# Semaphore accounting of the expert-output store loop: ACT, PE and GpSimd waits on s_y and s_yd

A Trainium2 kernel in raw Bass, reviewed for correctness before it was run.

## The reference

~~~python
import math
import jax, jax.numpy as jnp
from jax import lax
import numpy as np
D_MODEL = 1024
BATCH = 1
SEQ = 256
DEPTH = 2
CTX_LEN = 256
GRID_W = 64
W_A = D_MODEL // 4
A_GROUPS = 4
A_CHUNK = 128
W_B = D_MODEL // 4
CONV_W = 3
HEAD_DIM = 64
W_C = D_MODEL // 2
N_HEADS = W_C // HEAD_DIM
N_KV = 2
WINDOW = 128
BLOCK = 128
MIX_WIDTH = W_A + W_B + W_C
ROPE_BASE = 10000.0
QUARTER = HEAD_DIM // 4
ATTN_SCALE = HEAD_DIM ** -0.5
EPS = 1e-6
SPLITS = (W_A, 2 * W_A, 2 * W_A + W_B, 2 * W_A + 2 * W_B, 2 * W_A + 3 * W_B,
          2 * W_A + 3 * W_B + W_C, 2 * W_A + 3 * W_B + W_C + N_KV * HEAD_DIM)
KV_START = 2 * W_A + 3 * W_B + W_C
IN_COLS = KV_START + 2 * N_KV * HEAD_DIM
N_EXPERTS = 16
N_GROUPS = 4
EXPERTS_PER_GROUP = N_EXPERTS // N_GROUPS
TOP_K = 2
D_EXPERT = 512
kernel_name = "hybrid_parallel_mixer_diffusion_trunk"
def rms_norm(x, g):
    xf = x.astype(jnp.float32)
    y = xf * lax.rsqrt(jnp.mean(xf * xf, axis=-1, keepdims=True) + EPS)
    return (y * g.astype(jnp.float32)).astype(x.dtype)
def modulation(cvec, w_mod, b_mod):
    m = (jax.nn.silu(cvec) @ w_mod + b_mod)[:, None, :]
    return jnp.split(m, 6, axis=-1)
def axial_rope_tables(n, dtype):
    rows = n // GRID_W
    row = jnp.repeat(jnp.arange(rows, dtype=jnp.float32), GRID_W)
    col = jnp.tile(jnp.arange(GRID_W, dtype=jnp.float32), rows)
    inv = ROPE_BASE ** (-jnp.arange(QUARTER, dtype=jnp.float32) / QUARTER)
    ang = jnp.stack([row[:, None] * inv, col[:, None] * inv], axis=1)
    ang = ang[:, None]
    return jnp.cos(ang).astype(dtype), jnp.sin(ang).astype(dtype)
def apply_axial_rope(t, cos, sin):
    tr = t.reshape(t.shape[:-1] + (2, 2, QUARTER))
    t1, t2 = tr[..., 0, :], tr[..., 1, :]
    o1 = t1 * cos - t2 * sin
    o2 = t2 * cos + t1 * sin
    return jnp.stack([o1, o2], axis=-2).reshape(t.shape)
def chunk_gmlp(u, v, g_v, w_s, b_s):
    b_, n, _ = u.shape
    u = jax.nn.gelu(u)
    v = rms_norm(jax.nn.gelu(v), g_v)
    v = v.reshape(b_, n // A_CHUNK, A_CHUNK, A_GROUPS, W_A // A_GROUPS)
    s = jnp.einsum('hpq,bcqhd->bcphd', w_s, v) + b_s.T[None, None, :, :, None]
    return u * s.reshape(b_, n, W_A)
def short_gated_conv(bg, cg, h, w_conv):
    z = cg * h
    n = z.shape[1]
    zp = jnp.pad(z, ((0, 0), (1, 1), (0, 0)))
    y = zp[:, :n] * w_conv[0] + zp[:, 1:n + 1] * w_conv[1] + zp[:, 2:] * w_conv[2]
    return bg * y
def context_attention(q, k, v, sink):
    b_, L = q.shape[:2]
    g = N_HEADS // N_KV
    qg = q.reshape(b_, L, N_KV, g, HEAD_DIM)
    s = jnp.einsum('bqkgd,bskd->bkgqs', qg, k, preferred_element_type=jnp.float32) * ATTN_SCALE
    s_sink = jnp.broadcast_to(sink.astype(jnp.float32).reshape(1, N_KV, g, 1, 1), s.shape[:-1] + (1,))
    p = jax.nn.softmax(jnp.concatenate([s, s_sink], axis=-1), axis=-1)[..., :L].astype(v.dtype)
    o = jnp.einsum('bkgqs,bskd->bqkgd', p, v)
    return o.reshape(b_, L, N_HEADS * HEAD_DIM)
def window_attention(q, k, v, k_ctx, v_ctx, sink):
    b_, n = q.shape[:2]
    nb = n // BLOCK
    g = N_HEADS // N_KV
    L = k_ctx.shape[1]
    nl = 3 * BLOCK
    qb = q.reshape(b_, nb, BLOCK, N_KV, g, HEAD_DIM)
    def band(t):
        tp = jnp.pad(t.reshape(b_, nb, BLOCK, N_KV, HEAD_DIM), ((0, 0), (1, 1), (0, 0), (0, 0), (0, 0)))
        return jnp.concatenate([tp[:, :-2], tp[:, 1:-1], tp[:, 2:]], axis=2)
    kb, vb = band(k), band(v)
    s_loc = jnp.einsum('bnqkgd,bnskd->bnkgqs', qb, kb, preferred_element_type=jnp.float32) * ATTN_SCALE
    blk = jnp.arange(nb)[:, None, None]
    qpos = blk * BLOCK + jnp.arange(BLOCK)[None, :, None]
    kpos = (blk - 1) * BLOCK + jnp.arange(nl)[None, None, :]
    valid = (jnp.abs(qpos - kpos) <= WINDOW) & (kpos >= 0) & (kpos < n)
    s_loc = jnp.where(valid[None, :, None, None], s_loc, -jnp.inf)
    s_ctx = jnp.einsum('bnqkgd,bskd->bnkgqs', qb, k_ctx, preferred_element_type=jnp.float32) * ATTN_SCALE
    s_sink = jnp.broadcast_to(sink.astype(jnp.float32).reshape(1, 1, N_KV, g, 1, 1), s_ctx.shape[:-1] + (1,))
    p = jax.nn.softmax(jnp.concatenate([s_loc, s_ctx, s_sink], axis=-1), axis=-1).astype(v.dtype)
    o = (jnp.einsum('bnkgqs,bnskd->bnqkgd', p[..., :nl], vb)
         + jnp.einsum('bnkgqs,bskd->bnqkgd', p[..., nl:nl + L], v_ctx))
    return o.reshape(b_, n, N_HEADS * HEAD_DIM)
def grouped_moe(h, router_w, router_b, w_gate, w_up, w_down):
    n = h.shape[0]
    scores = jax.nn.sigmoid(jnp.einsum('nd,de->ne', h, router_w, preferred_element_type=jnp.float32))
    sel = (scores + router_b.astype(jnp.float32)).reshape(n, N_GROUPS, EXPERTS_PER_GROUP)
    group_score = jnp.sum(lax.top_k(sel, TOP_K)[0], axis=-1)
    best_group = jnp.argmax(group_score, axis=-1)
    in_group = jnp.take_along_axis(sel, best_group[:, None, None], axis=1)[:, 0]
    _, top_idx = lax.top_k(in_group, TOP_K)
    expert_idx = best_group[:, None] * EXPERTS_PER_GROUP + top_idx
    w = jnp.take_along_axis(scores, expert_idx, axis=-1)
    w = w / jnp.sum(w, axis=-1, keepdims=True)
    gates = jnp.sum(jax.nn.one_hot(expert_idx, N_EXPERTS, dtype=jnp.float32) * w[..., None], axis=1).astype(h.dtype)
    out = jnp.zeros_like(h)
    for e in range(N_EXPERTS):
        a = jax.nn.silu(h @ w_gate[e]) * (h @ w_up[e])
        out = out + gates[:, e:e + 1] * (a @ w_down[e])
    return out
def trunk_layer(x, xc, mod_x, mod_c, norm1_g, norm2_g, w_in, gmlp_g, w_s, b_s, conv_w, sink,
                w_out, router_w, router_b, w_gate, w_up, w_down, cos, sin, ctx_out):
    b_, n, d = x.shape
    L = xc.shape[1]
    sh1, sc1, g1, sh2, sc2, g2 = mod_x
    csh1, csc1, cg1, csh2, csc2, cg2 = mod_c
    hx = rms_norm(x, norm1_g) * (1 + sc1) + sh1
    hc = rms_norm(xc, norm1_g) * (1 + csc1) + csh1
    ux, vx, bx, cx, zx, qx, kx, vvx = jnp.split(hx @ w_in, SPLITS, axis=-1)
    qx = apply_axial_rope(qx.reshape(b_, n, N_HEADS, HEAD_DIM), cos, sin)
    kx = apply_axial_rope(kx.reshape(b_, n, N_KV, HEAD_DIM), cos, sin)
    vvx = vvx.reshape(b_, n, N_KV, HEAD_DIM)
    if ctx_out:
        uc, vc, bc, cc, zc, qc, kc, vvc = jnp.split(hc @ w_in, SPLITS, axis=-1)
    else:
        kc, vvc = jnp.split(hc @ w_in[:, KV_START:], 2, axis=-1)
    kc = kc.reshape(b_, L, N_KV, HEAD_DIM)
    vvc = vvc.reshape(b_, L, N_KV, HEAD_DIM)
    mix_x = jnp.concatenate([
        chunk_gmlp(ux, vx, gmlp_g, w_s, b_s),
        short_gated_conv(bx, cx, zx, conv_w),
        window_attention(qx, kx, vvx, kc, vvc, sink)], axis=-1) @ w_out
    x = x + g1 * mix_x
    if ctx_out:
        mix_c = jnp.concatenate([
            chunk_gmlp(uc, vc, gmlp_g, w_s, b_s),
            short_gated_conv(bc, cc, zc, conv_w),
            context_attention(qc.reshape(b_, L, N_HEADS, HEAD_DIM), kc, vvc, sink)], axis=-1) @ w_out
        xc = xc + cg1 * mix_c
    h2x = rms_norm(x, norm2_g) * (1 + sc2) + sh2
    if ctx_out:
        h2c = rms_norm(xc, norm2_g) * (1 + csc2) + csh2
        tokens = jnp.concatenate([h2x.reshape(-1, d), h2c.reshape(-1, d)], axis=0)
        y = grouped_moe(tokens, router_w, router_b, w_gate, w_up, w_down)
        x = x + g2 * y[:b_ * n].reshape(b_, n, d)
        xc = xc + cg2 * y[b_ * n:].reshape(b_, L, d)
    else:
        y = grouped_moe(h2x.reshape(-1, d), router_w, router_b, w_gate, w_up, w_down)
        x = x + g2 * y.reshape(b_, n, d)
    return x, xc
def setup_inputs(seed: int = 0) -> dict:
    key = jax.random.key(seed)
    ks = jax.random.split(key, 24)
    f32 = jnp.float32
    def nrm(k, shape, s):
        return jax.random.normal(k, shape, f32) * s
    return {
        "x": nrm(ks[0], (BATCH, SEQ, D_MODEL), 1.0),
        "c": nrm(ks[1], (BATCH, D_MODEL), 1.0),
        "ctx": nrm(ks[2], (BATCH, CTX_LEN, D_MODEL), 1.0),
        "c_ctx": nrm(ks[3], (D_MODEL,), 1.0),
        "w_mod": nrm(ks[4], (DEPTH, D_MODEL, 6 * D_MODEL), 0.5 * D_MODEL ** -0.5),
        "b_mod": nrm(ks[5], (DEPTH, 6 * D_MODEL), 0.02),
        "norm1_g": 1.0 + nrm(ks[6], (DEPTH, D_MODEL), 0.02),
        "norm2_g": 1.0 + nrm(ks[7], (DEPTH, D_MODEL), 0.02),
        "w_in": nrm(ks[8], (DEPTH, D_MODEL, IN_COLS), D_MODEL ** -0.5),
        "gmlp_g": 1.0 + nrm(ks[9], (DEPTH, W_A), 0.02),
        "w_s": nrm(ks[10], (DEPTH, A_GROUPS, A_CHUNK, A_CHUNK), A_CHUNK ** -0.5),
        "b_s": nrm(ks[11], (DEPTH, A_GROUPS, A_CHUNK), 0.02),
        "conv_w": nrm(ks[12], (DEPTH, CONV_W, W_B), CONV_W ** -0.5),
        "attn_sink": nrm(ks[13], (DEPTH, N_HEADS), 0.5),
        "w_out": nrm(ks[14], (DEPTH, MIX_WIDTH, D_MODEL), MIX_WIDTH ** -0.5),
        "router_w": nrm(ks[15], (D_MODEL, N_EXPERTS), D_MODEL ** -0.5),
        "router_b": nrm(ks[16], (N_EXPERTS,), 0.01),
        "w_gate": nrm(ks[17], (DEPTH, N_EXPERTS, D_MODEL, D_EXPERT), D_MODEL ** -0.5),
        "w_up": nrm(ks[18], (DEPTH, N_EXPERTS, D_MODEL, D_EXPERT), D_MODEL ** -0.5),
        "w_down": nrm(ks[19], (DEPTH, N_EXPERTS, D_EXPERT, D_MODEL), D_EXPERT ** -0.5),
        "final_g": 1.0 + nrm(ks[20], (D_MODEL,), 0.02),
    }
def reference(x, c, ctx, c_ctx, w_mod, b_mod, norm1_g, norm2_g, w_in, gmlp_g, w_s, b_s, conv_w,
              attn_sink, w_out, router_w, router_b, w_gate, w_up, w_down, final_g):
    n = x.shape[1]
    cos, sin = axial_rope_tables(n, x.dtype)
    xc = ctx
    for layer in range(DEPTH):
        mod_x = modulation(c, w_mod[layer], b_mod[layer])
        mod_c = modulation(c_ctx[None], w_mod[layer], b_mod[layer])
        x, xc = trunk_layer(x, xc, mod_x, mod_c, norm1_g[layer], norm2_g[layer], w_in[layer],
                            gmlp_g[layer], w_s[layer], b_s[layer], conv_w[layer], attn_sink[layer],
                            w_out[layer], router_w, router_b, w_gate[layer], w_up[layer], w_down[layer],
                            cos, sin, layer < DEPTH - 1)
    return rms_norm(x, final_g)
_drawn_inputs = setup_inputs
def setup_inputs(seed=0):
    import zlib
    import numpy as np
    out = dict(_drawn_inputs(seed))
    spreads = {}
    factors = {'gmlp_g': 6.049, 'b_s': 8.0, 'attn_sink': 21.756, 'final_g': 8.779}
    for name, (base, spread) in spreads.items():
        noise = np.random.default_rng([zlib.crc32(name.encode()), seed]).standard_normal(out[name].shape)
        drawn = base * np.exp(spread * noise) if base else spread * noise
        out[name] = __import__('jax').numpy.asarray(drawn.astype(out[name].dtype))
    for name, factor in factors.items():
        out[name] = (out[name] * factor).astype(out[name].dtype)
    return out
~~~

## The kernel before

This version passed the check below.

Parts that the change does not touch are left out, as marked.

~~~python
from contextlib import ExitStack
import numpy as np
import concourse.bass as bass
from concourse import mybir
F32 = mybir.dt.float32
I32 = mybir.dt.int32
U32 = mybir.dt.uint32
ALU = mybir.AluOpType
ACT = mybir.ActivationFunctionType
AX = mybir.AxisListType.X
P = 128
EPS = 1e-6
GRID_W = 64
ROPE_BASE = 10000.0
SLOTS = 64
RING = 3
MASKED = -1e30
C_ID, C_COS, C_SIN, C_MASK, C_IOTA = 0, 128, 256, 384, 640
N_CONST = 672
R_BEFORE, R_ONES, R_PREFIX = 0, 128, 256
def shape_constants(head_dim):
    quarter = head_dim // 4
# ... lines 23 to 29 left out
    consts = np.concatenate([
        np.eye(P), cos2[0], cos2[1], sin2[0], sin2[1],
        np.where(j > i, MASKED, 0.0), np.where(i > j, MASKED, 0.0),
        np.tile(np.arange(32), (P, 1)),
    ], axis=1).astype(np.float32)
    return consts
def router_constants(n_experts):
    i, j = np.arange(P)[:, None], np.arange(P)[None, :]
    before = (np.arange(n_experts)[None, :] < np.arange(n_experts + 1)[:, None]).reshape(1, -1)
    return np.concatenate([i < j, np.ones((P, P)), np.tile(before, (P, 1))], axis=1).astype(np.float32)
class Stage:
    def __init__(self, sem, total):
        self.sem, self.total = sem, total
    def at(self, layer, n):
        return layer * self.total + n
class Tally:
    def __init__(self, eng, sem):
# ... lines 47 to 53 left out
def hybrid_trunk(nc, x, c, ctx, c_ctx, w_mod, b_mod, norm1_g, norm2_g, w_in, gmlp_g, w_s, b_s,
                 conv_w, attn_sink, w_out, router_w, router_b, w_gate, w_up, w_down, final_g,
                 consts, rconsts, out):
    DEPTH, D, _ = w_mod.shape
    KD = D // P
    W_A = gmlp_g.shape[1]
    A_GROUPS = w_s.shape[1]
    NH = attn_sink.shape[1]
    HD = 64
    NKV = 2
    W_C = NH * HD
    W_B = conv_w.shape[2]
    COL_U, COL_V, COL_B, COL_C, COL_Z = 0, W_A, 2 * W_A, 2 * W_A + W_B, 2 * W_A + 2 * W_B
    COL_Q = 2 * W_A + 3 * W_B
    COL_K = COL_Q + W_C
    IN_COLS = w_in.shape[2]
    KV2 = IN_COLS - COL_K
    SCALE = HD ** -0.5
    NE = w_gate.shape[1]
    FE = w_gate.shape[3]
    KF = FE // P
    NX, NALL = 2, 4
    MODW = 6 * D
    NTILE = 2 * NALL * P // SLOTS + NE
    NG = 3
    NT = [NALL if l < DEPTH - 1 else NX for l in range(DEPTH)]
    es = ExitStack()
    with es:
        def sb(name, shape, dt=F32):
            return es.enter_context(nc.sbuf_tensor(name, shape, dt))
        def sem(name):
            return es.enter_context(nc.semaphore(name))
        def lsem(name):
            return [sem(f"{name}_{l}") for l in range(DEPTH)]
        mod_d = nc.dram_tensor("mod_rows", [DEPTH, 2, MODW], F32).ap()
        hsort = nc.dram_tensor("h_by_expert", [NTILE * SLOTS, D], F32).ap()
        ysort = nc.dram_tensor("y_by_expert", [NTILE * SLOTS, D], F32).ap()
        SLOT = 2 * KD * FE + KF * D
# ... lines 92 to 157 left out
        QW = W_C + 256
# ... lines 159 to 173 left out
        pb = [es.enter_context(nc.psum_tensor(f"bank{i}", [P, 512], F32)) for i in range(8)]
# ... lines 175 to 196 left out
        GROUPS = ['q', 'kv', 'v', 'c', 'z', 'b', 'u']
# ... lines 198 to 251 left out
        s_d = lsem('s_down')
        s_y = lsem('s_y')
        s_yd = lsem('s_ystored')
        s_g2 = Stage(sem("s_g2"), 32)
        s_yg = [Stage(sem(f's_ygather_{i}'), 64) for i in range(2)]
# ... lines 257 to 286 left out
        MTC = {}
# ... lines 288 to 291 left out
        N_ROWS = 110
# ... lines 293 to 366 left out
                    sp.dma_start(work(l, 2048 * s + 1024, 1024), mod_part(l, s, 3)).then_inc(s_a2.sem, 16)
                sp.wait_ge(s_gp.sem, s_gp.at(l, 2))
                sp.dma_start(vbuf[:, :], norm2_g[l].partition_broadcast(P)).then_inc(s_a2.sem, 16)
                sp.wait_ge(s_qtp.sem, s_qtp.at(l, NALL))
                sp.dma_start(work(l, 9216, 528), rconsts).then_inc(s_rc.sem, 16)
                sp.wait_ge(s_op.sem, s_op.at(l, 2 * NT[l]))
                load_expert(l, 1, l + 1)
                sp.wait_ge(s_h2.sem, s_h2.at(l, NT[l]))
                for s in range(NT[l] // 2):
                    sp.dma_start(vbuf[:, :] if s == 0 else ybuf[:, :], mod_part(l, s, 5)).then_inc(s_g2.sem, 16)
                sp.wait_ge(s_pos.sem, s_pos.at(l, 1))
                load_expert(l, 2, l + 2)
                with sp.Fori(0, (NE - 1) // RING - 1) as i:
                    for j in range(RING):
                        first = sp.value_load(tab[l][0:1, bass.ds(i * RING + (j + 1), 1)], min_val=0, max_val=NTILE)
                        sp.wait_ge(s_d[l], first)
                        load_expert(l, i * RING + (RING + j), l + j)
                first = sp.value_load(tab[l][0:1, NE - 3:NE - 2], min_val=0, max_val=NTILE)
                sp.wait_ge(s_d[l], first)
                load_expert(l, NE - 1, NE - 1 + l)
                if l == DEPTH - 1:
                    sp.wait_ge(s_scat.sem, s_scat.at(l, 32 * NT[l]))
                    sp.dma_start(qtbuf[:, 0:D], final_g.partition_broadcast(P)).then_inc(s_fg, 16)
            for t in range(NX):
                sp.wait_ge(s_fin, t + 1)
                sp.dma_start(out[0, t * P:(t + 1) * P, :], hr(DEPTH - 1, t)).then_inc(s_out, 16)
            sp.wait_ge(s_out, 16 * NX)
        @block.gpsimd
        def _(pool):
            nc.gpsimd.memset(work(0, 9984, 256), 0.0).then_inc(s_sctz, 1)
            def mod_rows(l):
                for g in range(NG):
                    if g:
                        pool.wait_ge(s_mr.sem, s_mr.at(l, g))
                    if l == 1 and g == 0:
                        pool.wait_ge(s_conv.sem, s_conv.at(0, 1))
                    for j in range(4):
                        n0 = (4 * g + j) * 512
                        pool.dma_start(bm(0)[32 * j:32 * j + 32, :], b_mod[l, n0:n0 + 512].partition_broadcast(32)).then_inc(s_bm.sem, 16)
                    pool.wait_ge(s_mr.sem, s_mr.at(l, g + 1))
                    for s in range(2):
                        pool.dma_start(mod_d[l, s, 2048 * g:2048 * g + 2048].rearrange("(j n) -> j n", j=4),
                                       mr(0)[s:P:32, :]).then_inc(s_modw.sem, 16)
            pl = Tally(pool, s_pl)
            def inv_root(dst, src, n):
                pl.link(nc.gpsimd.tensor_scalar(dst, src, 1.0 / n, EPS, ALU.mult, ALU.add))
                return nc.gpsimd.tensor_tensor(dst, dst, half, ALU.pow)
            half = st[:, 5, NALL:NALL + 1]
            pl.link(nc.gpsimd.memset(half, -0.5))
            mod_rows(0)
            for l in range(DEPTH):
                if l > 0:
                    pool.wait_ge(s_comb.sem, s_comb.at(l - 1, NT[l - 1]))
                nc.gpsimd.memset(qtbuf[:, 2048:4096], 0.0).then_inc(s_kz.sem, 1)
                if l == 0:
                    pool.wait_ge(s_kz.sem, s_kz.at(0, 1))
                    zero = qtbuf[64:128, 2048:3072]
                    for n in range(NTILE):
                        pool.dma_start(hsort[n * SLOTS:(n + 1) * SLOTS, :], zero).then_inc(s_hz, 16)
                        pool.dma_start(ysort[n * SLOTS:(n + 1) * SLOTS, :], zero).then_inc(s_hz, 16)
                for t in range(NALL):
                    pool.wait_ge(s_ss.sem, s_ss.at(l, t + 1))
                    inv_root(st[:, 1, t:t + 1], st[:, 0, t:t + 1], D).then_inc(s_r1.sem, 1)
                for t in range(NT[l]):
                    pool.wait_ge(s_vs.sem, s_vs.at(l, t + 1))
                    inv_root(st[:, 5, t:t + 1], st[:, 4, t:t + 1], W_A).then_inc(s_rv.sem, 1)
                if l == 0:
                    mod_rows(1)
                for t in range(NT[l]):
                    pool.wait_ge(s_ss2.sem, s_ss2.at(l, t + 1))
                    inv_root(st[:, 3, t:t + 1], st[:, 2, t:t + 1], D).then_inc(s_r2.sem, 1)
                if l == 0:
                    pool.wait_ge(s_hz, 32 * NTILE)
                pool.wait_ge(s_pos.sem, s_pos.at(l, 1))
                for t in range(NT[l]):
                    for k in range(2):
                        pool.indirect_dma_start(
                            out=hsort, out_offset=bass.IndirectOffsetOnAxis(ap=posi[:, k, t:t + 1].bitcast(U32), axis=0),
                            in_=h2[:, t, :], in_offset=None).then_inc(s_scat.sem, 16)
                pool.wait_ge(s_scat.sem, s_scat.at(l, 32 * NT[l]))
                pool.dma_start(hrow, hsort[0:SLOTS, :]).then_inc(s_hrow[l], 16)
                total = pool.value_load(tab[l][0:1, NE:NE + 1], min_val=NE, max_val=NTILE - 1)
                with pool.Fori(0, total) as T:
                    pool.wait_ge(s_hTp[l], T + 1)
                    pool.dma_start(hrow, hsort[bass.ds((T + 1) * SLOTS, SLOTS), :]).then_inc(s_hrow[l], 16)
                pool.wait_ge(s_hrow[l], total * 16 + 16)
                pool.wait_ge(s_yd[l], total * 32)
                pool.sem_inc(s_pool_passed, 1)
                for t in range(NT[l]):
                    if t >= 2:
                        pool.wait_ge(s_comb.sem, s_comb.at(l, t - 1))
                    for k in range(2):
                        pool.indirect_dma_start(
                            out=ybuf2(t, k), out_offset=None, in_=ysort,
                            in_offset=bass.IndirectOffsetOnAxis(ap=posi[:, k, t:t + 1].bitcast(U32), axis=0)).then_inc(s_yg[t % 2].sem, 16)
            for t in range(NX):
                pool.wait_ge(s_ssf, t + 1)
                inv_root(st[:, 1, t:t + 1], st[:, 0, t:t + 1], D).then_inc(s_rf, 1)
        @block.scalar
        def _(act):
            ac = Tally(act, s_ac)
            act.wait_ge(s_sctz, 1)
            act.wait_ge(s_ctp, 1)
            nc.scalar.activation(sct[:, :, 0:2], pb[0][:, 0:16].rearrange("p (s k) -> p k s", s=2), ACT.Silu).then_inc(s_sct, 1)
            for l in range(DEPTH):
                if l > 0:
                    act.wait_ge(s_comb.sem, s_comb.at(l - 1, NT[l - 1]))
                for t in range(NALL):
                    if l == 0:
                        if t in (0, NX):
                            act.wait_ge(s_x[t // NX], 16)
                    if t >= 2:
                        act.wait_ge(s_ta.sem, s_ta.at(l, 2 * (t - 1)))
                    if l == 0 and t == 0:
                        act.wait_ge(s_modpe.sem, s_modpe.at(0, 1))
                    nc.scalar.activation(hr(l, t % 2), xres[:, t, :], ACT.Square, accum_out=st[:, 0, t:t + 1]).then_inc(s_ss.sem, 1)
                    if t == 1:
                        act.wait_ge(s_mt.sem, s_mt.at(l, 1))
                    if t >= 1:
                        norm1_evac(nc, act, l, t - 1, s_ta, s_tA, pb, ht(l), a1t, mt, MTC, NX)
                norm1_evac(nc, act, l, NALL - 1, s_ta, s_tA, pb, ht(l), a1t, mt, MTC, NX)
                for n, (kind, i, eng) in enumerate(proj_jobs(l)):
                    if eng != "A":
                        continue
                    act.wait_ge(s_pj.sem, s_pj.at(l, n + 1))
                    bank = pb[n % 4]
                    N = NT[l] * P
                    if kind == "q":
                        ins = nc.scalar.copy(qk[:, i, 0:W_C], bank[:, :])
                    elif kind == "v":
                        ins = nc.scalar.activation(vt[:, i, :], bank[:, 0:W_A], ACT.Gelu_apprx_tanh)
                    elif kind == "c":
                        ins = nc.scalar.copy(cz(l)[:, i, 0:N], bank[:, 0:N])
                    elif kind == "b":
                        ins = nc.scalar.copy(mixt(l)[:, 2 + i, 0:N], bank[:, 0:N])
                    else:
                        ins = nc.scalar.activation(mixt(l)[:, i, 0:N], bank[:, 0:N], ACT.Gelu_apprx_tanh)
                    ins.then_inc(s_pA.sem, 1)
                for t in range(NT[l]):
                    act.wait_ge(s_qtp.sem, s_qtp.at(l, t + 1))
                    nc.scalar.copy(qT[:, :, t * P:(t + 1) * P], pb[4 + 2 * (t % 2)][:, :].rearrange("p (b t) -> p b t", b=4)).then_inc(s_qtA.sem, 1)
                S = steps(l)
                def copy_pt(i):
                    if i >= 0 and pt_engine(i) == "A":
                        n = keys(S[i][0])[1]
                        act.wait_ge(s_pt.sem, s_pt.at(l, i + 1))
                        if i >= 2:
                            act.wait_ge(s_pv.sem, s_pv.at(l, i - 1))
                        nc.scalar.copy(probt(l, i % 2)[:, 0:n // P, :], pb[6 + i % 2][:, 0:n].rearrange("p (k q) -> p k q", q=P)).then_inc(s_ptA.sem, 1)
                for i, (t, h) in enumerate(S):
                    n = keys(t)[1]
                    act.wait_ge(s_nm.sem, s_nm.at(l, i + 1))
                    if i >= 2:
                        act.wait_ge(s_pt.sem, s_pt.at(l, i - 1))
                    if t >= 2 and h == 0:
                        act.wait_ge(s_on.sem, s_on.at(l, t - 1))
                    nc.scalar.activation(prob(l, i % 2)[:, 0:n], pb[4 + i % 2][:, 0:n], ACT.Exp, bias=nmx[:, t % 2, h:h + 1],
                                         scale=SCALE, accum_out=rsum[:, t % 2, h:h + 1]).then_inc(s_ex.sem, 1)
                    nc.scalar.activation(esink[:, t % 2, h:h + 1], nmx[:, t % 2, h:h + 1], ACT.Exp,
                                         bias=sinkb[:, h:h + 1]).then_inc(s_es.sem, 1)
                    copy_pt(i - 1)
                copy_pt(len(S) - 1)
                for t in range(NT[l]):
                    act.wait_ge(s_ot.sem, s_ot.at(l, t + 1))
                    nc.scalar.copy(mixt(l)[:, 4:8, t * P:(t + 1) * P], pb[2 + t % 2][:, :].rearrange("p (k q) -> p k q", k=4)).then_inc(s_om.sem, 1)
                for t in range(NT[l]):
                    act.wait_ge(s_ox.sem, s_ox.at(l, 2 * t + 2))
                    nc.scalar.activation(h2[:, t, :], xres[:, t, :], ACT.Square, accum_out=st[:, 2, t:t + 1]).then_inc(s_ss2.sem, 1)
                for t in range(NT[l]):
                    act.wait_ge(s_h2p.sem, s_h2p.at(l, 2 * t + 1))
                    if t >= 2:
                        act.wait_ge(s_lg.sem, s_lg.at(l, t - 1))
                    nc.scalar.copy(hr(l, t % 2)[:, 0:512], pb[4 + 2 * (t % 2)][:, :]).then_inc(s_h2A.sem, 1)
                act.wait_ge(s_lg.sem, s_lg.at(l, NT[l]))
                nc.scalar.activation(work(l, rt0, 16 * NT[l]), pb[0][:, 0:16 * NT[l]], ACT.Sigmoid).then_inc(s_sig.sem, 1)
                act.wait_ge(s_pos.sem, s_pos.at(l, 1))
                total = act.value_load(tab[l][0:1, NE:NE + 1], min_val=NE, max_val=NTILE - 1)
                with act.Fori(0, total) as T:
                    for hf in range(2):
                        act.wait_ge(s_gu[l], T * 2 + (hf + 1))
                        nc.scalar.activation(sg[:, hf * 256:(hf + 1) * 256], pb[hf][0:SLOTS, 0:256], ACT.Silu).then_inc(s_si[l], 1)
                    act.wait_ge(s_d[l], T + 1)
                    act.wait_ge(s_yd[l], T * 32)
                    nc.scalar.copy(ysb, pb[4][:, :]).then_inc(s_y[l], 1)
                    act.wait_ge(s_y[l], T + 1)
                    for hf in range(2):
                        act.dma_start(ysort[bass.ds(T * SLOTS, SLOTS), hf * 512:(hf + 1) * 512],
                                      ysb[hf * SLOTS:(hf + 1) * SLOTS, :]).then_inc(s_yd[l], 16)
            l = DEPTH - 1
            for t in range(NX):
                act.wait_ge(s_comb.sem, s_comb.at(l, t + 1))
                nc.scalar.activation(hr(l, t), xres[:, t, :], ACT.Square, accum_out=st[:, 0, t:t + 1]).then_inc(s_ssf, 1)
        @block.tensor
        def _(pe):
            pe.wait_ge(s_const, 48)
            pe.wait_ge(s_cvec, 32)
            pe.transpose(pb[0][:, 0:16], work(0, 9216, 128)[0:16, :], ident[0:16, 0:16]).then_inc(s_ctp, 1)
            pe.wait_ge(s_sct, 1)
            def modulate(l, g, b):
                pe.wait_ge(s_wm[g].sem, s_wm[g].at(l, 64))
                if g:
                    pe.wait_ge(s_mr.sem, s_mr.at(l, g))
                for k in range(KD):
                    for j in range(4):
                        mm = pe.matmul(pb[3][32 * j:32 * j + 32, :], sct[:, k, :], wmodbuf(b)[:, j, k, :],
                                       start=(k == 0), stop=(k == KD - 1), tile_position=(0, 32 * j))
                mm.then_inc(s_modpe.sem, 1)
            modulate(0, 0, 1)
            modulate(0, 1, 0)
            modulate(0, 2, 1)
            for l in range(DEPTH):
                J = proj_jobs(l)
                pe.wait_ge(s_row.sem, s_row.at(l, 48))
                if l > 0:
                    pe.wait_ge(s_small.sem, s_small.at(l, 16 * 7))
                pe.transpose(pb[2][:, 0:N_ROWS], work(l, 9216, 128)[0:N_ROWS, :], ident[0:N_ROWS, 0:N_ROWS]).then_inc(s_mtp.sem, 1)
                pe.wait_ge(s_small.sem, s_small.at(l, 16 * 7))
                pe.wait_ge(s_mr.sem, s_mr.at(0, NG))
                for h in range(A_GROUPS):
                    mm = pe.transpose(pb[3][:, h * P:(h + 1) * P], ws_raw[:, h, :], ident)
                mm.then_inc(s_wsp.sem, 1)
                for t in range(NALL):
                    pe.wait_ge(s_hr.sem, s_hr.at(l, t + 1))
                    for hf in range(2):
                        if t >= 2:
                            copied = s_tA if hf == 0 else s_tV
                            pe.wait_ge(copied.sem, copied.at(l, t - 1))
                        for k in range(4):
                            kk = 4 * hf + k
                            mm = pe.transpose(pb[4 + (2 * t + hf) % 4][:, k * P:(k + 1) * P], hr(l, t % 2)[:, kk * P:(kk + 1) * P], ident)
                        mm.then_inc(s_ta.sem, 1)
                pe.wait_ge(s_tA.sem, s_tA.at(l, NALL))
                pe.wait_ge(s_tV.sem, s_tV.at(l, NALL))
                pe.wait_ge(s_mt.sem, s_mt.at(l, 1))
                pe.wait_ge(s_wst.sem, s_wst.at(l, 1))
                for n, (kind, i, _) in enumerate(J):
                    bank = pb[n % 4]
                    pe.wait_ge(s_win[kind].sem, s_win[kind].at(l, 16))
                    if n >= 4:
                        if J[n - 4][2] == "A":
                            pe.wait_ge(s_pA.sem, s_pA.at(l, evacuated(J, n - 3, "A")))
                        else:
                            pe.wait_ge(s_pV.sem, s_pV.at(l, evacuated(J, n - 3, "V")))
                    c0, N = cols_of[kind]
                    for k in range(KD):
                        if kind in ("q", "kv", "v"):
                            mm = pe.matmul(bank[:, 0:N], ht(l)[:, k, i * P:(i + 1) * P], win(l)[:, k, c0:c0 + N],
                                           start=(k == 0), stop=(k == KD - 1))
                        else:
                            mm = pe.matmul(bank[:, 0:NT[l] * P], win(l)[:, k, c0 + i * P:c0 + (i + 1) * P],
                                           ht(l)[:, k, 0:NT[l] * P], start=(k == 0), stop=(k == KD - 1))
                    mm.then_inc(s_pj.sem, 1)
                for t in range(NALL):
                    if t < NX:
                        pe.wait_ge(s_rope.sem, s_rope.at(l, t + 1))
                    else:
                        pe.wait_ge(s_pV.sem, s_pV.at(l, NALL))
                        pe.wait_ge(s_pA.sem, s_pA.at(l, min(t + 1, NT[l])))
                    if t >= 2:
                        pe.wait_ge(s_qtA.sem, s_qtA.at(l, min(t - 1, NT[l])))
                        pe.wait_ge(s_qtV.sem, s_qtV.at(l, t - 1))
                    if t < NT[l]:
                        for b in range(4):
                            pe.transpose(pb[4 + 2 * (t % 2)][:, b * P:(b + 1) * P], qk[:, t, b * P:(b + 1) * P], ident)
                    for b in range(2):
                        mm = pe.transpose(pb[5 + 2 * (t % 2)][:, b * P:(b + 1) * P], qk[:, t, W_C + b * P:W_C + (b + 1) * P], ident)
                    mm.then_inc(s_qtp.sem, 1)
                pe.wait_ge(s_vn.sem, s_vn.at(l, NT[l]))
                pe.wait_ge(s_pA.sem, s_pA.at(l, evacuated(J, len(J), "A")))
                pe.wait_ge(s_pV.sem, s_pV.at(l, evacuated(J, len(J), "V")))
                for j in range(2):
# ... lines 638 to 646 left out
                S = steps(l)
# ... lines 648 to 678 left out
                def turn_out(t):
                    pe.wait_ge(s_on.sem, s_on.at(l, t + 1))
                    if t >= 2:
                        pe.wait_ge(s_om.sem, s_om.at(l, t - 1))
                    for b in range(4):
                        mm = pe.transpose(pb[2 + t % 2][:, b * P:(b + 1) * P], qk[:, t, b * P:(b + 1) * P], ident)
                    mm.then_inc(s_ot.sem, 1)
                score(0)
                for i in range(len(S)):
                    if i + 1 < len(S):
                        score(i + 1)
                    turn(i)
                    if i >= 1:
                        values(i - 1)
                    if l == 0 and i in (7, 15, 24):
                        modulate(1, (7, 15, 24).index(i), 0)
                values(len(S) - 1)
                if l == 0:
                    pe.wait_ge(s_mr.sem, s_mr.at(1, NG))
                for t in range(NT[l]):
                    turn_out(t)
                pe.wait_ge(s_wout.sem, s_wout.at(l, 16))
                pe.wait_ge(s_om.sem, s_om.at(l, NT[l]))
                pe.wait_ge(s_gm.sem, s_gm.at(l, 4))
                pe.wait_ge(s_conv.sem, s_conv.at(l, 1))
                for t in range(NT[l]):
                    for hf in range(2):
                        n = 2 * t + hf
                        if n >= 4:
                            pe.wait_ge(s_og.sem, s_og.at(l, n - 3))
                        for k in range(KD):
                            mm = pe.matmul(pb[n % 4][:, :], mixt(l)[:, k, t * P:(t + 1) * P], wout(l)[:, k, hf * 512:(hf + 1) * 512],
                                           start=(k == 0), stop=(k == KD - 1))
                        mm.then_inc(s_op.sem, 1)
                for t in range(NT[l]):
                    pe.wait_ge(s_h2.sem, s_h2.at(l, t + 1))
                    for hf in range(2):
                        if t >= 2:
                            copied = s_h2A if hf == 0 else s_h2V
                            pe.wait_ge(copied.sem, copied.at(l, t - 1))
                        for k in range(4):
                            kk = 4 * hf + k
                            mm = pe.transpose(pb[4 + 2 * (t % 2) + hf][:, k * P:(k + 1) * P], h2[:, t, kk * P:(kk + 1) * P], ident)
                        mm.then_inc(s_h2p.sem, 1)
                    if t == 0:
                        pe.wait_ge(s_og.sem, s_og.at(l, 2 * NT[l]))
                    pe.wait_ge(s_h2A.sem, s_h2A.at(l, t + 1))
                    pe.wait_ge(s_h2V.sem, s_h2V.at(l, t + 1))
                    for k in range(KD):
                        mm = pe.matmul(pb[0][:, t * NE:(t + 1) * NE], hr(l, t % 2)[:, k * P:(k + 1) * P], rwb[:, k, :],
                                       start=(k == 0), stop=(k == KD - 1))
                    mm.then_inc(s_lg.sem, 1)
                pe.wait_ge(s_msk.sem, s_msk.at(l, 1))
                pe.wait_ge(s_rc.sem, s_rc.at(l, 16))
                rc = work(l, 9216, 528)
                chosen = work(l, rt0 + 64, 64)
                for t in range(NT[l]):
                    for u in range(t + 1):
                        lhs = rc[:, R_BEFORE:R_BEFORE + P] if u == t else rc[:, R_ONES:R_ONES + P]
                        pe.matmul(pb[1][:, t * NE:(t + 1) * NE], lhs, chosen[:, u * NE:(u + 1) * NE], start=(u == 0), stop=(u == t))
                for u in range(NT[l]):
                    mm = pe.matmul(pb[1][:, 64:64 + NE], rc[:, R_ONES:R_ONES + P], chosen[:, u * NE:(u + 1) * NE],
                                   start=(u == 0), stop=(u == NT[l] - 1))
                mm.then_inc(s_pre.sem, 1)
                def turn_rows():
                    for k in range(KD):
                        mm = pe.transpose(pb[5][:, k * SLOTS:(k + 1) * SLOTS], hrow[:, k * P:(k + 1) * P], ident[0:SLOTS, 0:SLOTS])
                    mm.then_inc(s_hTp[l], 1)
                def tile(T, n):
                    pe.wait_ge(s_hT[l], T + 1)
                    for hf in range(2):
                        for k in range(KD):
                            for r, w in ((0, wgate(n)), (1, wup(n))):
                                mm = pe.matmul(pb[hf][64 * r:64 * r + 64, 0:256], hTe[:, k, :], w[:, k, hf * 256:(hf + 1) * 256],
                                               start=(k == 0), stop=(k == KD - 1), tile_position=(0, 64 * r))
                        mm.then_inc(s_gu[l], 1)
                    pe.wait_ge(s_hrow[l], T * 16 + 32)
                    pe.sem_inc(s_passed, 1)
                    turn_rows()
                    for hf in range(2):
                        pe.wait_ge(s_a[l], T * 2 + (hf + 1))
                        pe.sem_inc(s_passed, 1)
                        for k in range(2):
                            mm = pe.transpose(pb[2 + hf][:, k * SLOTS:(k + 1) * SLOTS], ae[:, (2 * hf + k) * P:(2 * hf + k + 1) * P],
                                              ident[0:SLOTS, 0:SLOTS])
                        mm.then_inc(s_at[l], 1)
                    pe.wait_ge(s_y[l], T)
                    for hf in range(2):
                        pe.wait_ge(s_aT[l], T * 2 + (hf + 1))
                        for k in (2 * hf, 2 * hf + 1):
                            for r in range(2):
                                mm = pe.matmul(pb[4][64 * r:64 * r + 64, :], aTe[:, k, :], wdown(n)[:, k, r * 512:(r + 1) * 512],
                                               start=(k == 0), stop=(k == KF - 1), tile_position=(0, 64 * r))
                    mm.then_inc(s_d[l], 1)
                def expert(e, use, n):
                    r = n % RING
                    lo = pe.value_load(tab[l][0:1, bass.ds(e, 1)], min_val=0, max_val=NTILE)
                    hi = pe.value_load(tab[l][0:1, bass.ds(e + 1, 1)], min_val=0, max_val=NTILE)
                    pe.wait_ge(s_wgu[l][r], use * 32)
                    pe.wait_ge(s_wd[l][r], use * 16)
                    pe.sem_inc(s_passed, 1)
                    with pe.Fori(lo, hi) as T:
                        tile(T, n)
                pe.wait_ge(s_hrow[l], 16)
                pe.wait_ge(s_pos.sem, s_pos.at(l, 1))
                turn_rows()
                with pe.Fori(0, (NE - 1) // RING) as i:
                    for j in range(RING):
                        expert(i * RING + j, i + 1, l + j)
                expert(NE - 1, (NE - 1) // RING + 1, NE - 1 + l)
        @block.vector
        def _(dve):
            dv = Tally(dve, s_dv)
            link = dv.link
            V = nc.vector
            def modulation_sum(l, g):
                dve.wait_ge(s_bm.sem, s_bm.at(l, 64 * (g + 1)))
                dve.wait_ge(s_modpe.sem, s_modpe.at(l, g + 1))
                if g:
                    dve.wait_ge(s_modw.sem, s_modw.at(l, 32 * g))
                V.tensor_tensor(mr(0), pb[3][:, :], bm(0), ALU.add).then_inc(s_mr.sem, 1)
            for g in range(NG):
                modulation_sum(0, g)
            for l in range(DEPTH):
                J = proj_jobs(l)
                N = NT[l] * P
                dve.wait_ge(s_mtp.sem, s_mtp.at(l, 1))
                link(V.tensor_copy(mt[:, 0:N_ROWS], pb[2][:, 0:N_ROWS]))
                for s in range(2):
                    c0 = MTC["sc1", s]
                    ins = V.scalar_tensor_tensor(out=a1t[:, s, :], in0=mt[:, c0:c0 + KD], scalar=1.0, in1=mt[:, MT_N1:MT_N1 + KD],
                                                 op0=ALU.add, op1=ALU.mult)
                ins.then_inc(s_mt.sem, 1)
                dve.wait_ge(s_mt.sem, s_mt.at(l, 1))
                dve.wait_ge(s_wsp.sem, s_wsp.at(l, 1))
                V.tensor_copy(wst[:, :, :], pb[3][:, :].rearrange("p (h q) -> p h q", h=A_GROUPS)).then_inc(s_wst.sem, 1)
                V.tensor_scalar(nsink[:, :], sinkb[:, :], -1.0, None, ALU.mult).then_inc(s_nsink.sem, 1)
                def rows1(t):
                    dve.wait_ge(s_r1.sem, s_r1.at(l, t + 1))
                    V.tensor_scalar(hr(l, t % 2), xres[:, t, :], st[:, 1, t:t + 1], None, ALU.mult).then_inc(s_hr.sem, 1)
                rows1(0)
                for t in range(NALL):
                    if t + 1 < NALL:
                        rows1(t + 1)
                    dve.wait_ge(s_ta.sem, s_ta.at(l, 2 * t + 2))
                    s = t // NX
                    for k in range(4):
                        kk = 4 + k
                        b0 = MTC["sh1", s] + kk
                        ins = V.tensor_scalar(ht(l)[:, kk, t * P:(t + 1) * P], pb[4 + (2 * t + 1) % 4][:, k * P:(k + 1) * P],
                                              a1t[:, s, kk:kk + 1], mt[:, b0:b0 + 1], ALU.mult, ALU.add)
                    ins.then_inc(s_tV.sem, 1)
                def rope(t):
                    if t < NX:
                        q3 = qk[:, t, :].rearrange("p (h a b c) -> p h a b c", a=2, b=2, c=16)
                        r3 = ropet(l).rearrange("p (h a b c) -> p h a b c", a=2, b=2, c=16)
                        sn = cst[:, C_SIN + t * HD:C_SIN + (t + 1) * HD].rearrange("p (a b c) -> p a b c", a=2, b=2)
                        cs = cst[:, C_COS + t * HD:C_COS + (t + 1) * HD]
                        nh = QW // HD
                        for a in range(2):
                            for b in range(2):
                                ins = V.tensor_tensor(r3[:, :, a, b, :], q3[:, :, a, 1 - b, :],
                                                      sn[:, a, b, :].unsqueeze(1).broadcast_to([P, nh, 16]), ALU.mult)
                        link(ins)
                        qf = qk[:, t, :].rearrange("p (h d) -> p h d", d=HD)
                        link(V.tensor_tensor(qf, qf, cs.unsqueeze(1).broadcast_to([P, nh, HD]), ALU.mult))
                        V.tensor_tensor(qk[:, t, :], qk[:, t, :], ropet(l), ALU.add).then_inc(s_rope.sem, 1)
                        dve.wait_ge(s_rope.sem, s_rope.at(l, t + 1))
                def norm_v(t):
                    link(V.tensor_tensor(yc_flat[:, 0:W_A], vt[:, t, :], vt[:, t, :], ALU.mult))
                    V.tensor_reduce(st[:, 4, t:t + 1], yc_flat[:, 0:W_A], AX, ALU.add).then_inc(s_vs.sem, 1)
                    dve.wait_ge(s_rv.sem, s_rv.at(l, t + 1))
                    V.scalar_tensor_tensor(out=vt[:, t, :], in0=vt[:, t, :], scalar=st[:, 5, t:t + 1], in1=gvb[:, :],
# ... lines 852 to 903 left out
                S = steps(l)
# ... lines 905 to 973 left out
                T_, B = NT[l], NT[l] * NE // 4
                W = NT[l] * NE
# ... lines 976 to 1038 left out
                dve.wait_ge(s_pos.sem, s_pos.at(l, 1))
                total = dve.value_load(tab[l][0:1, NE:NE + 1], min_val=NE, max_val=NTILE - 1)
                copy_rows(1)
                with dve.Fori(0, total) as T:
                    for hf in range(2):
                        dve.wait_ge(s_si[l], T * 2 + (hf + 1))
# ... lines 1045 to 1074 left out
_INS = ["x", "c", "ctx", "c_ctx", "w_mod", "b_mod", "norm1_g", "norm2_g", "w_in", "gmlp_g", "w_s", "b_s", "conv_w",
        "attn_sink", "w_out", "router_w", "router_b", "w_gate", "w_up", "w_down", "final_g"]
_OUTS = [((1, 256, 1024), "float32")]
def kernel(**inputs):
# ... lines 1079 to 1087 left out
    for name, a in given.items():
        arrays[f"in_{name}_dram"] = a
        args.append(nc.dram_tensor(f"in_{name}_dram", a.shape, _mybir.dt.from_np(a.dtype), kind="ExternalInput").ap())
    for i, (shape, dtype) in enumerate(_OUTS):
        dt = _mybir.dt.from_np(_np.dtype(dtype))
        args.append(nc.dram_tensor(f"out_{i}_dram", shape, dt, kind="ExternalOutput").ap())
# ... lines 1094 to 1098 left out
~~~

## The change

The expert loop hands each output tile from PE's bank 4 to ACT's `ysb` and then to `ysort` in DRAM, guarded by `s_y` and `s_yd`. The change gives both semaphores an initial credit from ACT before the loop: one for `s_y`, and 32 for `s_yd`, which is one trip's worth of stores. Every wait on them is raised by the same amount. The first trip then waits for a real, positive count instead of zero, while later trips keep the same order as before.

~~~diff
--- before.py
+++ after.py
@@ -449,9 +449,9 @@
                 with pool.Fori(0, total) as T:
                     pool.wait_ge(s_hTp[l], T + 1)
                     pool.dma_start(hrow, hsort[bass.ds((T + 1) * SLOTS, SLOTS), :]).then_inc(s_hrow[l], 16)
                 pool.wait_ge(s_hrow[l], total * 16 + 16)
-                pool.wait_ge(s_yd[l], total * 32)
+                pool.wait_ge(s_yd[l], total * 32 + 32)
                 pool.sem_inc(s_pool_passed, 1)
                 for t in range(NT[l]):
                     if t >= 2:
                         pool.wait_ge(s_comb.sem, s_comb.at(l, t - 1))
@@ -540,16 +540,18 @@
                 act.wait_ge(s_lg.sem, s_lg.at(l, NT[l]))
                 nc.scalar.activation(work(l, rt0, 16 * NT[l]), pb[0][:, 0:16 * NT[l]], ACT.Sigmoid).then_inc(s_sig.sem, 1)
                 act.wait_ge(s_pos.sem, s_pos.at(l, 1))
                 total = act.value_load(tab[l][0:1, NE:NE + 1], min_val=NE, max_val=NTILE - 1)
+                act.sem_inc(s_y[l], 1)
+                act.sem_inc(s_yd[l], 32)
                 with act.Fori(0, total) as T:
                     for hf in range(2):
                         act.wait_ge(s_gu[l], T * 2 + (hf + 1))
                         nc.scalar.activation(sg[:, hf * 256:(hf + 1) * 256], pb[hf][0:SLOTS, 0:256], ACT.Silu).then_inc(s_si[l], 1)
                     act.wait_ge(s_d[l], T + 1)
-                    act.wait_ge(s_yd[l], T * 32)
+                    act.wait_ge(s_yd[l], T * 32 + 32)
                     nc.scalar.copy(ysb, pb[4][:, :]).then_inc(s_y[l], 1)
-                    act.wait_ge(s_y[l], T + 1)
+                    act.wait_ge(s_y[l], T + 2)
                     for hf in range(2):
                         act.dma_start(ysort[bass.ds(T * SLOTS, SLOTS), hf * 512:(hf + 1) * 512],
                                       ysb[hf * SLOTS:(hf + 1) * SLOTS, :]).then_inc(s_yd[l], 16)
             l = DEPTH - 1
@@ -761,9 +763,9 @@
                         for k in range(2):
                             mm = pe.transpose(pb[2 + hf][:, k * SLOTS:(k + 1) * SLOTS], ae[:, (2 * hf + k) * P:(2 * hf + k + 1) * P],
                                               ident[0:SLOTS, 0:SLOTS])
                         mm.then_inc(s_at[l], 1)
-                    pe.wait_ge(s_y[l], T)
+                    pe.wait_ge(s_y[l], T + 1)
                     for hf in range(2):
                         pe.wait_ge(s_aT[l], T * 2 + (hf + 1))
                         for k in (2 * hf, 2 * hf + 1):
                             for r in range(2):
~~~

## The check

The check is the build for the chip, then a run in the instruction-level simulator with its race detector on. The run must end, and the outputs must be finite and agree with the reference within bounds. The ways it can end:

A. it passes
B. a data race: two accesses to the same memory (SBUF, PSUM or DRAM) that nothing orders, a PSUM bank conflict among them
C. a semaphore race: a wait that different increments can meet, or an increment or clear that is not ordered with a wait and can change what the wait sees
D. deadlock or hang: instructions wait on each other for ever, whether the build finds the cycle, the simulator stops, or the run times out
E. NaN or inf turns up in an output or on the way
F. wrong values: finite, but they differ from the reference by more than the check allows
G. a read of memory that was never written or still holds another tile's data, or an access out of bounds
H. the build refuses the kernel: no space, an operand or instruction that the hardware rules do not allow, or a check of the builder such as low-precision accumulation
I. the chip stops the program with an error

## The review, before the run

**`s_y`, who increments.** ACT adds 1 once per layer with `act.sem_inc(s_y[l], 1)`. It then adds 1 per trip with `nc.scalar.copy(ysb, pb[4][:, :]).then_inc(s_y[l], 1)`. On entering trip T the count is T+1, and after that trip's copy it is T+2.

**`s_y`, who waits.**
- PE's `pe.wait_ge(s_y[l], T + 1)` means the credit plus T copies, so bank 4 has been drained of tile T-1 before `start=(k == 0)` overwrites it. This is the old guarantee.
- ACT's `act.wait_ge(s_y[l], T + 2)` cannot pass on the credit and older copies, which give only T+1. The two stores still follow the copy of their own tile.
- Had this stayed at T+1, the DMA would race the copy. It was moved.

**Can another increment meet PE's wait?** At T=0 PE needs 1, and only the credit exists. Copy 0 waits for `s_d >= 1`, which PE raises after passing this wait. The same chain holds on every trip.

**`s_yd`.** The credit is 32, and two stores add 16 each per trip.
- `act.wait_ge(s_yd[l], T * 32 + 32)` needs 32 at T=0 (the credit) and 64 at T=1 (the credit and both stores of trip 0). `ysb` is never rewritten while a store is reading it.
- Two stores are in flight on one semaphore, but the wait needs their full sum, so a partial count cannot pass.
- GpSimd's final wait is `total * 32 + 32`, exactly the end count. The gathers from `ysort` therefore start after every store has landed. Left at `total * 32`, it would have let the last tile's stores race the gathers. It was moved.

**Ranges.** `NTILE = 2*4*128/64 + 16 = 32` and `total` is at most 31, so the largest wait is 31*32+32 = 1024. The kernel already waits for 1024 with `pool.wait_ge(s_hz, 32 * NTILE)`. The expression form `T * 16 + 32` is already used on PE.

**Layers.** Both semaphores come from `lsem`, one per layer. The credit sits inside the layer loop and outside `Fori`, so each semaphore receives it once.

**Deadlock.**
- PE's first wait now needs ACT to reach the credit. ACT gets there after `s_pos` and a table load, neither of which depends on expert tiles.
- PE needs `s_a` of tile 0 earlier in the same tile. That depends on ACT's SiLU, which comes after the credit, so the new wait adds no cycle.
- ACT's first `s_yd` wait is met by its own earlier instruction in order.

**Completion semantics.** A sequencer increment does not by itself show that earlier engine work has finished. That is harmless here, because the credit stands for an empty `ysb` and a free bank 4, not for a result. PE already waits for the mask and the position table through other semaphores.

**Data, shapes, numerics.** No operand, address, bank or engine assignment changed. Uninitialised reads are as before: `hsort` and `ysort` are zeroed under `s_hz`.

**Least trust.** `act.sem_inc(s_yd[l], 32)` puts a sequencer increment on a semaphore that only DMAs raised in the code shown. The Trainium skill's DMA page advises dedicating a semaphore to DMA and having it at zero at the first DMA use. A builder or detector enforcing that literally would object. The increment is a multiple of 16, is issued by the same queue ahead of every store, and no wait can confuse it with a store, so the ordering itself is sound. The second doubt is a waiter on `s_y` or `s_yd` in the lines left out. DVE's visible loop uses `s_si`, and its share of the work touches neither `ysb` nor bank 4.

Extra register expressions on ACT (`T + 2`, `T * 32 + 32`) are a small build risk.

A 78%, B 3%, C 7%, D 3%, E 1%, F 1%, G 1%, H 5%, I 1%.

Forecast: A

## The result

The version passed the check.

## Which parts matter

Each of these was run through the same check:

- the change without its part at lines 453 to 453 (from `pool.wait_ge(s_yd[l], total * 32)`) of the kernel before: failed with a data race ("RaceCondition: Single-core race (core 0) / WRITE(weight_ring) without proper synchronization with prior op READ(weight_ring) which is PE instruction #1982, but this WRITE is only synchronized with PE instructions through #1964. The current op is SDMA packets on SWDGE queue 0 (qPoolDynamic) engines 0,1,2,3,4,5,6,7,8,9,10,11,12,13,14,15 (#132 on engine 0). / Prior Instruction I-2738 :  PE Matmult out=[dt.float32@bank1_set+32768:[[512, 64], [1, 256]]] in=[dt.float32@weight_ring_set+4352:[[36864, 128], [1, 256]], dt.float32@qk_tokens_set+1024:[[3584, 128], [")
- the change without its part at lines 544 to 544 (from `with act.Fori(0, total) as T:`) of the kernel before: deadlocked ("DeadlockException: Deadlock detected! / simulate(): machine quiescent with 6 timeline(s) still parked — deadlock: /   core 0 I-2462: parked on SemWait { wait: SyncWait { sync_type: semaphore, id: 205, ant_name: Some("s_y_0"), wait_mode: sem_ge_reg, wait_value: None, wait_reg: Some("PE_tmp_2398") }, receive_overhead_ns: 12 }")
- the change without its part at lines 549 to 551 (from `act.wait_ge(s_yd[l], T * 32)`) of the kernel before: failed with a data race ("RaceCondition: Single-core race (core 0) / READ(qk_tokens) without proper synchronization with prior op WRITE(qk_tokens) which is Activation instruction #135, but this READ is only synchronized with Activation instructions through #134. The current op is SDMA packets on HWDGE queue of Activation (qActDynamicHW) engines 0,1,2,3,4,5,6,7,8,9,10,11,12,13,14,15 (#0 on engine 0). / Prior Instruction I-1061 : ACT TensorCopy wait:S[s_ystored_0]>=R[Activation_tmp_1058] out=[dt.float32@qk_tokens_set+2816:[[3584, 128], [1, 512]]] in=[dt.float32@bank4_set:[[512, 128")

## Why

The change gives `s_y` a start of 1 and `s_yd` a start of 32, once per layer, and raises every visible wait on them by the same amount. Each semaphore comes from `lsem`, one per layer, and the credits sit outside `act.Fori`. Four places carry the change; three were run with the part left out.

**The credits.** In code order, PE's tile waits at `pe.wait_ge(s_y[l], T + 1)`, then issues the down matmuls, whose last one raises `s_d`. ACT waits at `act.wait_ge(s_d[l], T + 1)`, then on `s_yd`, then issues the copy that raises `s_y`. On trip 0 PE needs 1, and only the credit can supply it, because the first copy stands behind PE's own later `s_d`. Without the credits the run deadlocked, parked on `s_y_0` with a `PE_tmp` register. The message prints one of six parked timelines. By the code ACT would be held at `s_d`, and even past it `s_yd` would be 0 against 32.

**ACT's own waits.** After the copy of trip T, `s_y` stands at T+2, so `act.wait_ge(s_y[l], T + 2)` cannot pass on older counts. With these lines left as before, `T + 1` is met by the credit at trip 0, and the store may read `ysb` before the copy finishes. That run failed with an unordered READ of `qk_tokens` against the ACT TensorCopy out of bank 4. The prior instruction's wait on `s_ystored_0` places it in layer 0.

The same part restored `T * 32` for `s_yd`. That would let a copy overwrite `ysb` before the previous trip's stores have landed. This half alone was not run.

**GpSimd's final wait.** The end count is 32 + 32 × total, exactly `total * 32 + 32`. Left at `total * 32`, the wait passes after the stores of tiles 0 to total−2. Those stores follow `s_d` ≥ total−1, so PE is known to be done only through tile total−2.

GpSimd's other guard on PE does not help. Its last loop trip needs `s_hTp` ≥ total, which PE reaches in `turn_rows` of tile total−2, since one `turn_rows` precedes the loop.

The run without this part reported a `qPoolDynamic` write into `weight_ring` against a PE matmul read. The output, 64 partitions by 256 columns at `bank1_set+32768`, is `pb[1]` from partition 64: the up projection with `hf` = 1. By the count it belongs to the last tile of its layer. So the wait orders more than the stores in `ysort`: it also holds the gathers back until PE has finished with the weights. That the write is the gather into `ybuf2` is inferred, since its placement is not printed.

**PE's wait.** `pe.wait_ge(s_y[l], T + 1)` means T copies are done before bank 4 is overwritten. No run leaves this part out alone.

A slip here might not have shown. ACT waits for its own copy of tile T−1 before SiLU of trip T, DVE waits on `s_si` of that trip, and PE waits on `s_a` of that trip before reaching bank 4. The line where DVE raises `s_a` is not printed, so this second chain is likely, not proved.

**What stays open.** The failures settle that the credits, ACT's pair of waits and GpSimd's wait are each needed in this version. They do not separate the two credits, or ACT's two waits, from each other.

## On a chip

The credit makes `s_yd` 32 before ACT's first store, while the Trainium skill's DMA page asks that a semaphore used by DMA be dedicated to it and stand at 0 at its first DMA use. The simulator accepted this; nothing shown says what a chip does with it.

## The review in hindsight

The forecast was right. The step that decided it was counting each semaphore as credit plus work: T+1 on entry and T+2 after the copy for `s_y`, and 32 + 32 × total at the end for `s_yd`. Its warning that an unmoved `s_y` wait lets "the DMA would race the copy" is what the run without that part reported.

One consequence was drawn too narrowly. For GpSimd's wait the review said the old value "would have let the last tile's stores race the gathers". The race reported was a GpSimd-queue write into `weight_ring` against a PE weight read. The placement of the gather's target is not printed, but the visible counts of `s_hTp` and `s_d` show that this wait is also what tells GpSimd that PE has finished the last tile.

The review also treated PE's wait as the guard of bank 4 without noting that the `s_a` chain probably gives the same order. The letter did not depend on either point.

## What to carry to other kernels

When a semaphore is given a starting credit, recount every waiter on every engine, the one after the loop included. A wait left at its old value passes one round early, and a raised wait without the credit can deadlock on trip 0; both were seen here. For each wait, ask what else it orders beyond the buffer it is named for. A wait on the last store also proved that the matmuls behind it were done reading their weights. Before giving a credit to a semaphore that DMAs raise, as `s_yd` is here, check it against the DMA page's statement that such a semaphore must be 0 at its first DMA use; a pass in the simulator does not answer that for a chip.
